# A change to a kernel

A Trainium2 kernel in Tile. Each change is traced through the code before it is run; then its result is given, and at the end why.

## The inputs

From the reference program:

~~~python
D_MODEL = 1024
BATCH = 1
SEQ = 512
DEPTH = 1
MIX_WIDTH = D_MODEL
SSM_WIDTH = MIX_WIDTH // 2
ATTN_WIDTH = MIX_WIDTH - SSM_WIDTH
SSM_GROUP = 16
SSM_GROUPS = SSM_WIDTH // SSM_GROUP
SSM_STATE = 64
HEAD_DIM = 64
N_HEADS = ATTN_WIDTH // HEAD_DIM
IDX_HEADS = 8
IDX_DIM = 64
TOPK_MAX = 256
QBLOCK = 32
NUM_BUCKETS = 32
MAX_DISTANCE = 128
EPS = 1e-6
DT_MIN = 1e-3
DT_MAX = 1e-1
SPLITS = (SSM_WIDTH, SSM_WIDTH, ATTN_WIDTH, ATTN_WIDTH, ATTN_WIDTH, ATTN_WIDTH,
          IDX_HEADS * IDX_DIM, IDX_DIM, IDX_HEADS)
IN_WIDTH = 2 * SSM_WIDTH + 4 * ATTN_WIDTH + IDX_HEADS * IDX_DIM + IDX_DIM + IDX_HEADS
kernel_name = "hybrid_s5_dsa_parallel_heads"
~~~

The reference program's inputs, by name, type and shape:

~~~text
x: float32 [1, 512, 1024]
c: float32 [1, 1024]
rel_bias: float32 [32, 8]
norm_g: float32 [1, 1024]
w_ada: float32 [1, 1024, 3072]
b_ada: float32 [1, 3072]
w_in: float32 [1, 1024, 3656]
q_gain: float32 [1, 64]
k_gain: float32 [1, 64]
a_re: float32 [1, 32, 64]
a_im: float32 [1, 32, 64]
log_dt: float32 [1, 32]
b_re: float32 [1, 32, 64, 16]
b_im: float32 [1, 32, 64, 16]
c_re: float32 [1, 32, 16, 64]
c_im: float32 [1, 32, 16, 64]
d_skip: float32 [1, 512]
w_glu: float32 [1, 512, 512]
b_glu: float32 [1, 512]
w_out: float32 [1, 1024, 1024]
~~~

## The kernel

This version passes the check below. Parts that the changes do not touch are left out, as marked.

~~~python
import bisect
import math
from contextlib import ExitStack
import numpy as np
import concourse.bass as bass
import concourse.tile as tile
from concourse import mybir
from concourse._compat import with_exitstack
F32 = mybir.dt.float32
F32R = mybir.dt.float32r
BF16 = mybir.dt.bfloat16
I32 = mybir.dt.int32
AF = mybir.ActivationFunctionType
ALU = mybir.AluOpType
AX = mybir.AxisListType
def _rearrange(arr, pattern, sizes):
    def parse(side):
        out, group = [], None
        for w in side.replace("(", " ( ").replace(")", " ) ").split():
            if w == "(":
                group = []
            elif w == ")":
# ... lines 23 to 29 left out
    left, right = (parse(s) for s in pattern.split("->"))
# ... lines 31 to 40 left out
class View:
    def __init__(self, base, arr, chain, dtype):
        self.base, self.arr, self.chain, self.dtype = base, arr, chain, dtype
    shape = property(lambda self: self.arr.shape)
    def _step(self, arr, fn, dtype=None):
        return View(self.base, arr, self.chain + (fn,), dtype or self.dtype)
    def __getitem__(self, key):
        return self._step(self.arr[key], lambda x: x[key])
    def rearrange(self, pattern, **sizes):
        return self._step(_rearrange(self.arr, pattern, sizes), lambda x: x.rearrange(pattern, **sizes))
    def unsqueeze(self, axis):
        return self._step(np.expand_dims(self.arr, axis), lambda x: x.unsqueeze(axis))
    def to_broadcast(self, shape):
        return self._step(np.broadcast_to(self.arr, shape), lambda x: x.to_broadcast(shape))
    def bitcast(self, dtype):
        return self._step(self.arr, lambda x: x.bitcast(dtype), dtype)
    def raw(self, shape, fn):
        return self._step(np.broadcast_to(np.int8(0), shape), fn)
    def real(self):
        x = self.base.made
        for fn in self.chain:
            x = fn(x)
        return x
class Tile(View):
    def __init__(self, plan, pool, name, shape, dtype):
        super().__init__(self, np.broadcast_to(np.int8(0), tuple(shape)), (), dtype)
        self.pool, self.name, self.made, self.slot = pool, name, None, None
        self.writer, self.readers, self.users = None, [], []
        self.left = 0
class Op:
    __slots__ = ("n", "ways", "reads", "writes", "deps", "succ", "stage", "prio", "wait", "ready", "need")
ACT_SETS = {AF.Silu: "silu", AF.Sin: "silu", AF.Sqrt: "sqrt", AF.Exp: "exp", AF.Tanh: "exp",
            AF.Gelu_apprx_tanh: "gelu"}
def _free(v):
    return int(np.prod(v.shape[1:])) if isinstance(v, View) else 1
def _cost(eng, method, args, kw):
    vs = [a for a in list(args) + list(kw.values()) if isinstance(a, View)]
    out = kw.get("out", args[0] if args else None)
    ps = any(v.base.pool == "psum" for v in vs)
    n = max(_free(v) for v in vs)
    if eng == "PE":
        if method == "transpose":
            return 0.84 * args[2].shape[1] + 1
        lhs, rhs = args[1], args[2]
# ... lines 85 to 96 left out
        if method in ("tensor_copy", "tensor_scalar", "tensor_scalar_mul") and not ps:
# ... lines 98 to 102 left out
    if eng == "POOL":
        if method == "memset":
            return 100 + 0.6 * n
        if method == "tensor_scalar":
            return 162 + 0.832 * n + 83 * any(isinstance(a, View) for a in args[2:])
        if method == "tensor_copy":
            return 150 + 3.3 * n
        if method in ("iota", "affine_select"):
            return 140 + 0.85 * n
        bc = any(0 in v.arr.strides[1:] and len(v.chain) > 0 and v.base.arr.size != v.arr.size for v in vs)
        return 148 + (2.1 if bc else 1.667) * n
    return 50
class Plan:
    LAT = 110
    LAT_PE = 170
    def __init__(self, slots, stages, window, keep):
        self.slots, self.stages, self.window, self.keep = slots, stages, window, keep
        self.ops, self.stage = [], None
        self.count = {}
    def tile(self, pool, name, shape, dtype=F32, early=False):
        t = Tile(self, pool, name, shape, dtype)
        t.early = early
        return t
    def record(self, ways):
        op = Op()
        op.n, op.ways, op.stage = len(self.ops), ways, self.stage
        eng, method, args, kw = ways[0]
        out = [args[0] if "out" not in kw else kw["out"]]
        if "accum_out" in kw:
            out.append(kw["accum_out"])
        if method == "tensor_tensor_reduce":
            out.append(args[7])
        w = []
        for v in out:
            if isinstance(v, View) and v.base not in w:
                w.append(v.base)
        r = []
        for v in list(args) + list(kw.values()):
            if isinstance(v, View) and not any(v is o for o in out) and v.base not in r:
                r.append(v.base)
        op.reads, op.writes, op.deps, op.succ = r, w, set(), []
        for t in r:
            if t.writer is None:
                raise ValueError(f"{t.name} is read before it is written")
            op.deps.add(t.writer)
        for t in w:
            if t.writer is not None:
                op.deps.add(t.writer)
            op.deps.update(t.readers)
            t.writer, t.readers = op.n, []
        for t in r:
            if t not in w:
                t.readers.append(op.n)
        for t in set(r) | set(w):
            t.users.append(op.n)
        op.deps.discard(op.n)
        self.count[op.stage] = self.count.get(op.stage, 0) + 1
        self.ops.append(op)
    def schedule(self):
        ops, seen, held = self.ops, {}, []
        for op in ops:
            t0, span = self.stages[op.stage]
            i = seen[op.stage] = seen.get(op.stage, -1) + 1
            op.prio = t0 + span * i / self.count[op.stage]
            op.wait, op.ready, op.need = len(op.deps), 0.0, []
            for d in op.deps:
                ops[d].succ.append(op.n)
        for op in ops:
            for t in op.writes:
                if t.users[0] == op.n and t.pool in self.slots:
                    t.left = len(t.users)
                    (held if t.early else op.need).append(t)
        engines = ("PE", "DVE", "ACT", "POOL", "SP")
        free = dict.fromkeys(engines, 0.0)
        hw = dma = 0.0
        slots = {p: [(0.0, s) for s in range(k)] for p, k in self.slots.items()}
        for t in held:
            t.slot = slots[t.pool].pop(0)[1]
        avail = {e: [] for e in engines}
        end, order, table = [0.0] * len(ops), [], None
        pending = sorted(range(len(ops)), key=lambda n: ops[n].prio)
        done, front = [False] * len(ops), 0
        def enter(op):
            for e, *_ in op.ways:
                avail[e].append(op)
        for op in ops:
            if not op.wait:
                enter(op)
        costs = {}
        want = {p: sorted(o.prio for o in ops for t in o.need if t.pool == p) for p in self.slots}
        while len(order) < len(ops):
            while done[pending[front]]:
                front += 1
            limit = ops[pending[front]].prio + self.window
            pick = None
            for e in engines:
                here = free[e]
                for op in avail[e]:
                    if op.need:
                        if op.prio > limit:
                            continue
                        r, ok = op.ready, True
                        for p in {t.pool for t in op.need}:
                            k = sum(t.pool == p for t in op.need)
                            ahead = min(self.keep[p], bisect.bisect_left(want[p], op.prio))
                            if len(slots[p]) < k + ahead:
                                ok = False
                                break
                            r = max(r, sorted(slots[p])[k - 1][0])
                        if not ok:
                            continue
                    else:
                        r = op.ready
                    start = max(r, here)
# ... lines 217 to 226 left out
                    if len(op.ways) > 1:
                        fin = {}
                        for w in op.ways:
                            c = costs.get((op.n, w[0]))
                            if c is None:
                                c = costs[op.n, w[0]] = _cost(*w)
                            fin[w[0]] = max(r, free[w[0]]) + c
                        if fin[e] > min(fin.values()) + 350:
                            continue
                    pick = (key, e, op, start)
            if pick is None:
                left = [o for o in ops if not done[o.n]]
                raise RuntimeError("no instruction can be placed: " + str(
                    [(o.n, o.stage, o.ways[0][1], [t.name for t in o.need]) for o in left[:12]])
                    + str({p: len(v) for p, v in slots.items()}))
            _, e, op, start = pick
            way = next(w for w in op.ways if w[0] == e)
            for t in op.need:
                del want[t.pool][bisect.bisect_left(want[t.pool], op.prio)]
                best = min(slots[t.pool])
                slots[t.pool].remove(best)
                t.slot = best[1]
            if e == "SP":
                v = next(a for a in list(way[2]) + list(way[3].values()) if isinstance(a, View))
                size = v.arr.size * (2 if v.dtype == BF16 else 4)
                hw = max(hw, start) + 450
                free[e] = start + 60
                dma = max(dma, hw + 900) + size / 335.0
                fin = dma + 900
            else:
                c = costs.get((op.n, e))
                if c is None:
                    c = _cost(*way)
                if e == "ACT":
# ... lines 261 to 271 left out
            for n in op.succ:
                o = ops[n]
                o.ready = max(o.ready, fin)
                o.wait -= 1
                if not o.wait:
                    enter(o)
            for t in set(op.reads) | set(op.writes):
# ... lines 279 to 284 left out
    def issue(self, order, engines, make):
        for op, (eng, method, args, kw) in order:
            for t in op.writes:
                if t.made is None:
                    t.made = make(t)
            val = lambda a: a.real() if isinstance(a, View) else a
            getattr(engines[eng], method)(*[val(a) for a in args], **{k: val(a) for k, a in kw.items()})
class Eng:
    def __init__(self, plan, name):
        self._plan, self._name = plan, name
    def __getattr__(self, method):
        return lambda *a, **k: self._plan.record([(self._name, method, a, k)])
SEQ, D = 512, 1024
NK = D // 128
HEADS, HD = 8, 64
EPS = 1e-6
MAGIC = 1.5 * 2.0 ** 23
BIG = 1e30
TWO_PI = 2.0 * math.pi
LN2_HI = 0.693359375
LN2_LO = -2.12194440e-4
SIN_SCALE = 6.283185
SLOTS = {"t2": 66, "raw": 4, "ws": 8, "w2": 4, "psum": 8, "m8": 8}
BYTES = {"t2": 2048, "raw": 4096, "ws": 4096, "w2": 2560, "m8": 32}
KEEP = {"t2": 10, "raw": 1, "ws": 2, "w2": 2, "psum": 2, "m8": 2}
WINDOW = 60.0
STAGES = {
# ... lines 312 to 325 left out
def _two_pi_parts():
    c1 = np.float32(6.28125)
    r = TWO_PI - float(c1)
    c2 = (np.array(r, np.float32).view(np.uint32) & np.uint32(0xFFFFE000)).view(np.float32)
    return float(c1), float(c2), float(np.float32(r - float(c2)))
def bucket_rows():
    dist = np.maximum(511 - np.arange(640), 0)
    big = 16 + (np.log(np.maximum(dist, 1).astype(np.float32) / np.float32(16))
                / np.float32(math.log(8)) * np.float32(16)).astype(np.int32)
    b = np.where(dist < 16, dist, np.minimum(big, 31))
    return (np.arange(32)[:, None] == b[None, :]).astype(np.float32)
def record(P, a, out):
    V, S, G, T, N = (Eng(P, e) for e in ("DVE", "ACT", "POOL", "PE", "SP"))
    def stage(name):
        P.stage = name
    def t2(name, dtype=F32, shape=(128, 512)):
        return P.tile("t2", name, shape, dtype)
    def bank(name):
        return P.tile("psum", name, (128, 512))
    def small(name, shape, dtype=F32):
        return P.tile("const", name, shape, dtype)
    def f(v):
        return v.bitcast(F32)
    def hi(dst, src, only="APV"):
        ways = [("ACT", "activation", (dst, src, AF.Copy), {}),
                ("POOL", "tensor_scalar", (dst, src, 1.0, 1.0), dict(op0=ALU.mult, op1=ALU.mult)),
                ("DVE", "tensor_copy", (dst, src), {})]
        P.record([w for w in ways if w[0][0].replace("D", "V") in only])
    def tt(op, dst, x, y, only="VP"):
        ways = [("DVE", "tensor_tensor", (dst, x, y), dict(op=op)), ("POOL", "tensor_tensor", (dst, x, y), dict(op=op))]
        P.record([w for w in ways if w[0][0].replace("D", "V") in only])
    def lo(dst, src, h):
        tt(ALU.subtract, dst, src, f(h))
    def evac(dst, src):
        P.record([("ACT", "activation", (dst, src, AF.Copy), {}), ("DVE", "tensor_copy", (dst, src), {})])
    def mm3(o, lh, ll, rh, rl, first, last):
        T.matmul(o, lh, rh, start=first, stop=False)
        T.matmul(o, lh, rl, start=False, stop=False)
        T.matmul(o, ll, rh, start=False, stop=last)
# ... lines 365 to 367 left out
    w_ada = a["w_ada"][0].rearrange("(k p) n -> p k n", p=128)
# ... lines 369 to 371 left out
    ident = small("ident", [128, 128])
    G.memset(ident, 1.0)
    G.affine_select(out=ident, in_=ident, pattern=[[1, 128]], compare_op=ALU.is_equal,
                    fill=0.0, base=0, channel_multiplier=-1)
# ... lines 376 to 380 left out
    pc = bank("pc")
    T.transpose(pc[:, 0:8], cs, ident[0:8, 0:8])
    cpad = small("cpad", [128, 8, 32])
    G.memset(cpad, 0.0)
    V.tensor_copy(cpad[:, :, 0], pc[:, 0:8])
    stage("x")
    xt = []
    for j in range(4):
        for hf in range(2):
            xj = t2(f"x{j}{hf}")
            N.dma_start(xj, xv[:, j, hf * 512:(hf + 1) * 512])
            xt.append(xj)
    ss = small("ss", [128, 8])
    for j in range(4):
        for hf in range(2):
            junk = t2("junk")
            S.activation(junk, xt[2 * j + hf], AF.Square, accum_out=ss[:, 2 * j + hf:2 * j + hf + 1])
    ms = small("ms", [128, 4])
    ssv = ss.rearrange("p (j h) -> p j h", h=2)
    V.tensor_add(ms, ssv[:, :, 0], ssv[:, :, 1])
    V.tensor_scalar(ms, ms, 1.0 / D, EPS, op0=ALU.mult, op1=ALU.add)
    def rsqrt(dst, src, shape, nm):
        r, t = small(nm + "_s", shape), small(nm + "_t", shape)
        S.activation(r, src, AF.Sqrt)
        V.reciprocal(dst, r)
        V.tensor_mul(t, dst, dst)
        V.tensor_mul(t, t, src)
        V.tensor_scalar(t, t, -0.5, 1.5, op0=ALU.mult, op1=ALU.add)
        V.tensor_mul(dst, dst, t)
    rstd = small("rstd", [128, 4])
    rsqrt(rstd, ms, [128, 4], "rs")
    for hf in range(2):
        for j in range(4):
            xj = xt[2 * j + hf]
            P.record([("DVE", "tensor_scalar", (xj, xj, rstd[:, j:j + 1], None), dict(op0=ALU.mult)),
                      ("POOL", "tensor_scalar", (xj, xj, rstd[:, j:j + 1], 1.0), dict(op0=ALU.mult, op1=ALU.mult)),
                      ("ACT", "activation", (xj, xj, AF.Copy), dict(scale=rstd[:, j:j + 1]))])
    stage("cols")
    stg = small("stg", [128, 128])
    ld2 = small("ld2", [48, 2])
    G.memset(stg, 0.0)
    N.dma_start(stg[48:72, :], a["b_ada"][0].rearrange("(r p) -> r p", p=128))
    N.dma_start(stg[72:80, :], a["norm_g"][0].rearrange("(r p) -> r p", p=128))
    N.dma_start(stg[80:84, :], a["b_glu"][0].rearrange("(r p) -> r p", p=128))
    N.dma_start(stg[0:16, :], a["a_re"][0].rearrange("(m h) p -> m (h p)", h=2))
    N.dma_start(stg[16:32, :], a["a_im"][0].rearrange("(m h) p -> m (h p)", h=2))
    N.dma_start(ld2[32:48, :], a["log_dt"][0].rearrange("(m h) -> m h", h=2))
    for r in range(4):
        N.dma_start(stg[84:100, 32 * r:32 * r + 32], a["d_skip"][0].rearrange("(m c) -> m c", c=32))
    for r, nm in ((100, "q_gain"), (101, "k_gain")):
        for h in range(2):
            N.dma_start(stg[r:r + 1, h * 64:(h + 1) * 64], a[nm])
    V.tensor_copy(stg[32:48, :].rearrange("m (h p) -> m h p", h=2),
                  ld2[32:48, :].unsqueeze(2).to_broadcast([16, 2, 64]))
    pst = bank("pst")
    T.transpose(pst[:, 0:128], stg, ident)
    pcol = small("pcol", [128, 104])
    V.tensor_copy(pcol, pst[:, 0:104])
    ar, ai, ldt = pcol[:, 0:16], pcol[:, 16:32], pcol[:, 32:48]
    b_sh, b_sc, gcol = pcol[:, 48:56], pcol[:, 56:64], pcol[:, 72:80]
    bglu, dsk = pcol[:, 80:84], pcol[:, 84:100]
    gains = small("gains", [128, 2])
    V.tensor_scalar_mul(gains[:, 0:1], pcol[:, 100:101], -0.125)
    V.tensor_copy(gains[:, 1:2], pcol[:, 101:102])
    hbglu = small("hbglu", [128, 4])
    V.tensor_scalar_mul(hbglu, bglu, 0.5)
    stage("mod0")
    hT_hi, hT_lo = [], []
    p_idx = [P.tile("psum", f"pi{o}", (128, 512), early=True) for o in range(5)]
    for b, (k0, nk) in enumerate(((0, 1), (1, 1), (2, 2), (4, 2), (6, 2))):
        stage(f"mod{b}")
        w = 128 * nk
        pm = bank("pm")
        for kk in range(0, NK, 2 // nk):
            wa = t2("wa", shape=(128, 2 // nk, 2, w))
            for e in range(2 // nk):
                N.dma_start(wa[:, e], w_ada[:, kk + e, 0:2048].rearrange("p (s n) -> p s n", s=2)
                            [:, :, 128 * k0:128 * k0 + w])
            for e in range(2 // nk):
                g = (kk + e) % 4
                T.matmul(pm[32 * g:32 * g + 32, 0:2 * w], cpad[:, kk + e, :],
                         wa[:, e].rearrange("p s n -> p (s n)"), start=(kk + e < 4), stop=(kk + e >= 4))
        rr = t2("modrow", shape=(128, 2 * w))
        evac(rr, pm[:, 0:2 * w])
        pmt = bank("pmt")
        for i in range(2 * nk):
            T.transpose(pmt[:, i * 128:(i + 1) * 128], rr[:, i * 128:(i + 1) * 128], ident)
        m4 = small(f"m4{b}", [128, 2, nk])
        V.tensor_reduce(m4, pmt[:, 0:2 * w].rearrange("p (s i g r) -> p s i g r", s=2, g=4, r=32)[:, :, :, :, 0],
                        axis=AX.X, op=ALU.add)
        Ac, Bc = small(f"Ac{b}", [128, nk]), small(f"Bc{b}", [128, nk])
        V.tensor_add(Bc, m4[:, 0], b_sh[:, k0:k0 + nk])
        V.tensor_add(Ac, m4[:, 1], b_sc[:, k0:k0 + nk])
        V.scalar_tensor_tensor(Ac, Ac, 1.0, gcol[:, k0:k0 + nk], op0=ALU.add, op1=ALU.mult)
        for k in range(k0, k0 + nk):
# ... lines 476 to 486 left out
            wr = P.tile("raw", "wr", [128, 584], F32)
            N.dma_start(wr, w_in[:, k, 3072:3656])
            wh, wl = P.tile("ws", "wh", [128, 584], F32R), P.tile("ws", "wl", [128, 584], F32R)
# ... lines 490 to 505 left out
    G.affine_select(out=causal, in_=causal, pattern=[[-1, 128]], compare_op=ALU.is_ge,
                    fill=-BIG, base=0, channel_multiplier=1)
# ... lines 508 to 517 left out
    G.iota(nrow, pattern=[[1, 128]], base=0, channel_multiplier=0, allow_small_or_imprecise_dtypes=True)
# ... lines 519 to 523 left out
    serial = [0]
    def st(shape=(128, 16), dtype=F32):
        serial[0] += 1
        return small(f"st{serial[0]}", shape, dtype)
    def exp_exact(src):
        k, r, q, e = st(), st(), st(), st(dtype=I32)
        V.tensor_scalar(k, src, 1.0 / math.log(2.0), MAGIC, op0=ALU.mult, op1=ALU.add)
        V.tensor_scalar(k, k, MAGIC, None, op0=ALU.subtract)
# ... lines 532 to 536 left out
        V.tensor_scalar(q, q, 1.0, None, op0=ALU.add)
# ... lines 538 to 542 left out
    are = st()
# ... lines 544 to 548 left out
    V.tensor_scalar(kq, kq, MAGIC, None, op0=ALU.subtract)
# ... lines 550 to 561 left out
    def cmul(orr, oi, xr, xi, yr, yi, shape):
        t1, t3 = st(shape), st(shape)
        V.tensor_mul(t1, xi, yi)
        V.tensor_mul(orr, xr, yr)
        V.tensor_sub(orr, orr, t1)
        V.tensor_mul(t3, xi, yr)
        V.tensor_mul(oi, xr, yi)
        V.tensor_add(oi, oi, t3)
# ... lines 570 to 591 left out
    V.tensor_scalar(tq, f4, MAGIC, MAGIC, op0=ALU.add, op1=ALU.subtract)
    V.tensor_sub(f4, f4, tq)
    Bm, Cm = [], []
    for nm in ("b_re", "b_im"):
        bt = t2(nm + "_t", shape=(128, 16, 16))
        N.dma_start(bt, a[nm][0].rearrange("(m h) p c -> (h p) m c", h=2))
        Bm.append(bt)
    for nm in ("c_re", "c_im"):
        cl = t2(nm + "_l", shape=(128, 4, 64))
        N.dma_start(cl, a[nm][0].rearrange("(r g) c p -> (g c) r p", r=4))
        pcm = bank("pcm")
        cd = t2("cd", shape=(128, 4, 2, 64))
        V.tensor_copy(cd, cl.unsqueeze(2).to_broadcast([128, 4, 2, 64]))
        for r in range(4):
            T.transpose(pcm[:, r * 128:(r + 1) * 128], cd[:, r].rearrange("p a b -> p (a b)"), ident)
        ct = small(nm + "_t", [128, 16, 16])
        pv_ = pcm.rearrange("p (m h c) -> p m h c", h=2, c=16)
        for h in range(2):
            evac(ct[64 * h:64 * h + 64], pv_[64 * h:64 * h + 64, :, h, :])
        Cm.append(ct)
    def bc(col):
        return col.unsqueeze(2).to_broadcast([128, 16, 16])
    Bbr, Bbi, tb = st((128, 16, 16)), st((128, 16, 16)), t2("tb", shape=(128, 16, 16))
    V.tensor_mul(Bbr, Bm[0], bc(cfr))
# ... lines 616 to 621 left out
    HALVES = [(slice(64 * h, 64 * h + 64), slice(16 * h, 16 * h + 16)) for h in range(2)]
    def cprod(Xr, Xi, q, nd, nm, dst, neg):
        sh = [128, 4, nd, 16]
        xr = Xr[:, 4 * q:4 * q + 4].unsqueeze(2).to_broadcast(sh)
        xi = Xi[:, 4 * q:4 * q + 4].unsqueeze(2).to_broadcast(sh)
        pr_ = Pr[:, 0:nd, 4 * q:4 * q + 4].rearrange("p d m -> p m d").unsqueeze(3).to_broadcast(sh)
        pi_ = Pi[:, 0:nd, 4 * q:4 * q + 4].rearrange("p d m -> p m d").unsqueeze(3).to_broadcast(sh)
        o = [t2(nm + f"o{e}", shape=(128, 4, nd, 16)) for e in range(2)]
        t = [t2(nm + f"t{e}", shape=(128, 4, nd, 16)) for e in range(2)]
        for e in range(2):
            G.memset(dst[e], 0.0)
        tt(ALU.mult, o[0], xr, pr_)
        tt(ALU.mult, t[0], xi, pi_)
        tt(ALU.mult, o[1], xi, pr_)
        tt(ALU.mult, t[1], xr, pi_)
        for p_, c_ in HALVES:
            tt(ALU.subtract, dst[0][p_, :, :, c_], o[0][p_], t[0][p_])
            if neg:
                V.scalar_tensor_tensor(dst[1][p_, :, :, c_], o[1][p_], -1.0, t[1][p_],
                                       op0=ALU.mult, op1=ALU.subtract)
            else:
                tt(ALU.add, dst[1][p_, :, :, c_], o[1][p_], t[1][p_])
    Q = (128, 4, 128)
    def tables(q):
        stage(f"tab{q}")
        xa, xk = t2("xa", shape=Q), t2("xk", shape=Q)
        tt(ALU.mult, xa, f4[:, 4 * q:4 * q + 4].unsqueeze(2).to_broadcast(list(Q)),
           nrow.unsqueeze(1).to_broadcast(list(Q)))
        V.tensor_scalar(xk, xa, MAGIC, MAGIC, op0=ALU.add, op1=ALU.subtract)
        tt(ALU.subtract, xa, xa, xk)
        s_, c_ = t2(f"sin{q}", shape=Q), t2(f"cos{q}", shape=Q)
        S.activation(s_, xa, AF.Sin, scale=SIN_SCALE)
        S.activation(xk, xa, AF.Abs)
        S.activation(c_, xk, AF.Sin, scale=-SIN_SCALE, bias=hpi)
        CS[q] = (c_, s_)
        pw_ = [t2(f"padw{e}", shape=(128, 4, 4, 32)) for e in range(2)]
        cprod(Bbr, Bbi, q, 4, "bw", pw_, False)
        for e in range(2):
            pt_ = bank("ptw")
            for m in range(4):
                T.transpose(pt_[:, m * 128:(m + 1) * 128], pw_[e][:, m].rearrange("p d c -> p (d c)"), ident)
            W1[q, e] = t2(f"w1_{e}{q}")
            evac(W1[q, e], pt_)
        w2 = [P.tile("w2", f"w2_{e}{q}", [128, 4, 5, 32]) for e in range(2)]
        cprod(Cm[0], Cm[1], q, 5, "cw", w2, True)
        W2[q] = w2
        bb = [t2(f"bb{e}", shape=(128, 4, 4, 32)) for e in range(2)]
        for e, src in ((0, Bbr), (1, Bbi)):
            G.memset(bb[e], 0.0)
            for p_, c_ in HALVES:
                hi(bb[e][p_, :, :, c_], src[p_, 4 * q:4 * q + 4].unsqueeze(2).to_broadcast([64, 4, 4, 16]), "AV")
        pK = bank("pK")
        for m in range(4):
            o = pK[:, m * 128:(m + 1) * 128]
            for e in range(2):
                T.matmul(o, bb[e][:, m].rearrange("p j c -> p (j c)"),
                         w2[e][:, m, 0:4].rearrange("p d c -> p (d c)"), start=(e == 0), stop=(e == 1))
        Tt = t2(f"T{q}", shape=Q)
        G.memset(Tt, 0.0)
# ... lines 681 to 683 left out
            evac(Tt[r, :, (3 - jj) * 32:128], pKv[r, :, 0:(jj + 1) * 32])
        for m in range(4):
            V.scalar_tensor_tensor(Tt[:, m], flip, dsk[:, 4 * q + m:4 * q + m + 1], Tt[:, m],
                                   op0=ALU.mult, op1=ALU.add)
        TT[q] = Tt
    stage("idx")
    KH, KL = t2("KH", F32R), t2("KL", F32R)
    pk = p_idx[4]
    for h in range(2):
        evac(KH[64 * h:64 * h + 64], pk[0:64])
    for h in range(2):
        V.tensor_sub(KL[64 * h:64 * h + 64], pk[0:64], f(KH[0:64]))
    wix = t2("wix")
    S.activation(wix[64:72], pk[64:72], AF.Copy, scale=float(np.float32(8) ** -0.5))
    pw = bank("pw")
    wcol = small("wcol", [128, 4, 8])
    for i in range(1, 4):
        T.transpose(pw[:, i * 8:(i + 1) * 8], wix[64:72, i * 128:(i + 1) * 128], ident[64:72, 64:72])
    V.tensor_copy(wcol[:, 1:4], pw[:, 8:32].rearrange("p (i h) -> p i h", h=8))
    qix = []
    for o in range(4):
        s0, s1, src = t2(f"qi{o}_0", F32R), t2(f"qi{o}_1", F32R), p_idx[o]
        evac(s0[0:64], src[0:64])
        evac(s1[64:128], src[64:128])
        V.tensor_sub(s0[64:128], src[0:64], f(s0[0:64]))
        V.tensor_sub(s1[0:64], src[64:128], f(s1[64:128]))
        qix += [s0, s1]
    stage("rel")
    acc = {}
    for ti in range(1, 4):
        W = 128 * (ti + 1)
        acc[ti] = t2(f"acc{ti}")
        for h in range(HEADS):
            pr = bank("pr")
            T.matmul(pr[:, :W], qix[h][:, ti * 128:(ti + 1) * 128], KH[:, :W], start=True, stop=False)
            T.matmul(pr[:, :W], qix[h][:, ti * 128:(ti + 1) * 128], KL[:, :W], start=False, stop=True)
            rl = t2("rl")
# ... lines 721 to 730 left out
    for r in range(16):
        for ti in range(1, 4):
            W = 128 * (ti + 1)
            if r == 0:
                work[ti] = t2(f"work{ti}")
            m8 = P.tile("m8", "m8", [128, 8], F32)
            src = acc[ti] if r == 0 else work[ti]
            V.max(m8, src[:, :W])
            V.match_replace(work[ti][:, :W], m8, src[:, :W], -3e38)
    for ti in range(1, 4):
        W = 128 * (ti + 1)
        masks[ti] = small(f"mask{ti}", [128, W], BF16)
        V.tensor_scalar(masks[ti], work[ti][:, :W], -2e38, BIG, op0=ALU.is_gt, op1=ALU.mult)
    def block(cols):
        us = []
        for u in range(2):
            wr = P.tile("raw", "wr4", [128, 4, 2, 128], F32)
            if cols[1] == cols[0] + 128:
                N.dma_start(wr.rearrange("p k s n -> p k (s n)"), w_in[:, 4 * u:4 * u + 4, cols[0]:cols[0] + 256])
            else:
                for s_, c0 in enumerate(cols):
                    N.dma_start(wr[:, :, s_, :], w_in[:, 4 * u:4 * u + 4, c0:c0 + 128])
            wh, wl = P.tile("ws", "wh4", [128, 4, 2, 128], F32R), P.tile("ws", "wl4", [128, 4, 2, 128], F32R)
            hi(wh, wr)
            lo(wl, wr, wh)
            us.append((wh, wl))
        return us
    def proj_ch(cols, done):
        us = block(cols)
        for s_ in range(2):
            p = bank("pp")
            for k in range(NK):
                wh, wl = us[k // 4]
                mm3(p, wh[:, k % 4, s_, :], wl[:, k % 4, s_, :], hT_hi[k], hT_lo[k], k == 0, k == NK - 1)
            done(s_, p)
    def proj_tok(c0, pairs, lhs, done):
        us = block((c0, c0 + 128))
        for b_, pair in enumerate(pairs):
            p = bank("pt")
            for e, j in enumerate(pair):
                for k in range(NK):
                    wh, wl = us[k // 4]
                    mm3(p[:, e * 256:(e + 1) * 256], lhs(hT_hi[k], j), lhs(hT_lo[k], j),
                        wh[:, k % 4].rearrange("p s n -> p (s n)"), wl[:, k % 4].rearrange("p s n -> p (s n)"),
                        k == 0, k == NK - 1)
            done(b_, p)
    UQ, zt_q = {}, {}
    def u_half(hf):
        stage(f"u{hf}")
        for q in (2 * hf, 2 * hf + 1):
            UQ[q] = t2(f"ur{q}", shape=(128, 4, 4, 32))
        def done(b_, p):
            for e in range(2):
                evac(UQ[2 * hf + e][:, :, 2 * b_:2 * b_ + 2, :],
                     p.rearrange("n (j q m c) -> n q m j c", j=2, q=2, m=4)[:, e])
        proj_tok(256 * hf, ((3, 2), (1, 0)), lambda h, j: h[:, j::4], done)
    def ssm_quad(q):
        stage(f"ssm{q}")
        pu = bank("pu")
        for m in range(4):
            T.transpose(pu[:, m * 128:(m + 1) * 128], UQ[q][:, m].rearrange("p a b -> p (a b)"), ident)
        U = t2("U", shape=Q)
        evac(U.rearrange("p a b -> p (a b)"), pu)
# ... lines 794 to 825 left out
        py = bank("py")
# ... lines 827 to 842 left out
    def qk_proj(i):
        stage(f"qk{i}")
        def done(s_, p):
            t, sq = t2(f"qk{i}{s_}"), t2("sq")
            evac(t, p)
            S.activation(sq, p, AF.Square)
            T.matmul(psq[32 * i:32 * i + 32, :], blk[:, s_, :], sq, start=(s_ == 0), stop=(s_ == 1))
            qk[i, s_] = t
        proj_ch((1024 + 128 * i, 1536 + 128 * i), done)
    v_t = {}
    def v_half(hf):
        stage(f"v{hf}")
        def done(b_, p):
            v_t[hf, b_] = t2(f"v{hf}{b_}")
            evac(v_t[hf, b_], p)
        proj_tok(2048 + 256 * hf, ((0, 1), (2, 3)), lambda h, i: h[:, i * 128:(i + 1) * 128], done)
    msq, rqk = small("msq", [128, 4, 4, 4]), small("rqk", [128, 4, 4, 4])
    def norms():
        stage("norm")
        nsq = t2("nsq")
        V.tensor_scalar(nsq, psq, 1.0 / HD, EPS, op0=ALU.mult, op1=ALU.add)
        pn = bank("pn")
        for ti in range(4):
            T.transpose(pn[:, ti * 128:(ti + 1) * 128], nsq[:, ti * 128:(ti + 1) * 128], ident)
        V.tensor_copy(msq, pn.rearrange("p (t i r) -> p t i r", t=4, i=4)[:, :, :, 0:4])
        rsqrt(rqk, msq, [128, 4, 4, 4], "rq")
    bd, bskew = P.tile("dram", "bd", [8, 640]), P.tile("dram", "bskew", [8, 128 * 385])
    def bias_rows():
        stage("bias")
        oh, oh2, rb = t2("oh", shape=(32, 512)), t2("oh2", shape=(32, 128)), small("rb", [32, 8])
        N.dma_start(oh, a["bucket"][:, 0:512])
        N.dma_start(oh2, a["bucket"][:, 512:640])
        N.dma_start(rb, a["rel_bias"])
        pb, pb2 = bank("pb"), bank("pb2")
        T.matmul(pb[0:8, :], rb, oh, start=True, stop=True)
        T.matmul(pb2[0:8, 0:128], rb, oh2, start=True, stop=True)
        brow, brow2 = t2("brow", shape=(8, 512)), t2("brow2", shape=(8, 128))
        V.tensor_scalar_mul(brow, pb[0:8, :], -1.0)
        V.tensor_scalar_mul(brow2, pb2[0:8, 0:128], -1.0)
        N.dma_start(bd[:, 0:512], brow)
        N.dma_start(bd[:, 512:640], brow2)
        N.dma_start(bskew.rearrange("h (p n) -> h p n", n=385)[:, :, 0:384],
                    bd.raw((8, 128, 384), lambda t: bass.AP(tensor=t.tensor, offset=t.offset + 256,
                                                            ap=[[640, 8], [0, 128], [1, 384]])))
    szt = {}
    def z_proj(n, c0):
        stage(f"z{n}")
        def done(s_, p):
            szt[c0 + 128 * s_] = t2(f"sz{c0}{s_}")
            S.activation(szt[c0 + 128 * s_], p, AF.Silu)
        proj_ch((c0, c0 + 128), done)
    y_hi, y_lo = [None] * 8, [None] * 8
    po_, sums_ = {}, {}
    def split_y(kt, y):
        y_hi[kt], y_lo[kt] = t2(f"yh{kt}", F32R), t2(f"yl{kt}", F32R)
        hi(y_hi[kt], y)
        lo(y_lo[kt], y, y_hi[kt])
    def attention(i):
        stage(f"at{i}")
        qs, ks_, nrm = [None, None], [None, None], []
        for s_ in range(2):
            pbx = bank("pbx")
            for ti in range(4):
                for h in range(2):
                    T.matmul(pbx[64 * h:64 * h + 64, ti * 128:(ti + 1) * 128],
                             rqk[:, ti, i, 2 * s_ + h:2 * s_ + h + 1].to_broadcast([128, 64]), ident,
                             start=True, stop=True)
            t = qk[i, s_]
            V.scalar_tensor_tensor(t, t, gains[:, s_:s_ + 1], pbx, op0=ALU.mult, op1=ALU.mult)
            nrm.append(t)
        qn, kn = nrm
        kl = t2("kl", F32R)
        for h in range(2):
            r = slice(64 * h, 64 * h + 64)
            o = slice(64 - 64 * h, 128 - 64 * h)
            qs[h], ks_[h] = t2(f"qs{h}", F32R), t2(f"ks{h}", F32R)
            hi(qs[h][r], qn[r])
            lo(qs[h][o], qn[r], qs[h][r])
            hi(ks_[h][r], kn[r])
            hi(ks_[h][o], kn[r])
        for h in range(2):
            r = slice(64 * h, 64 * h + 64)
            lo(kl[r], kn[r], ks_[h][r])
        Gt = []
        for h in range(2):
            g, hd = t2(f"G{h}"), 2 * i + h
            N.dma_start(g[:, 0:256], bd.raw((128, 256), lambda t, hd=hd: bass.AP(
                tensor=t.tensor, offset=t.offset + hd * 640, ap=[[0, 128], [1, 256]])))
            N.dma_start(g[:, 256:512], bskew.raw((128, 256), lambda t, hd=hd: bass.AP(
                tensor=t.tensor, offset=t.offset + hd * 128 * 385 + 127, ap=[[384, 128], [1, 256]])))
            Gt.append(g)
        sums, po = small(f"sums{i}", [128, 4, 2]), bank("po")
        for ti in range(4):
            W = 128 * (ti + 1)
            ts_ = slice(ti * 128, ti * 128 + 128)
            for h in range(2):
                r, hd = slice(64 * h, 64 * h + 64), 2 * i + h
                pl = bank("pl")
                T.matmul(pl[:, :W], qs[h][:, ts_], ks_[h][:, :W], start=True, stop=False)
                T.matmul(pl[:, :W], qs[h][r, ts_], kl[r, :W], start=False, stop=False)
                T.matmul(pl[:, :W], identb, masks[ti][:, :W], start=False, stop=True)
                lg, nm = t2("lg"), P.tile("m8", "nm", [128, 1], F32)
# ... lines 945 to 973 left out
    def unit2(src, c0, u):
        wr = P.tile("raw", "wr2", [128, 2, 512], F32)
        N.dma_start(wr, src[:, 2 * u:2 * u + 2, c0:c0 + 512])
        wh, wl = P.tile("ws", "wh2", [128, 2, 512], F32R), P.tile("ws", "wl2", [128, 2, 512], F32R)
        hi(wh, wr)
        lo(wl, wr, wh)
        return wh, wl
# ... lines 981 to 1002 left out
    def gate_rows():
        stage("gate")
        for hf in range(2):
# ... lines 1006 to 1008 left out
            for kk in range(NK):
                if kk % 2 == 0:
                    wa = P.tile("raw", "wag", [128, 2, 512], F32)
# ... lines 1012 to 1058 left out
def hybrid_kernel(ctx: ExitStack, tc, a, out, taps=None):
    nc = tc.nc
    P = Plan(SLOTS, STAGES, WINDOW, KEEP)
    record(P, a, out)
    order = P.schedule()
    const = ctx.enter_context(tc.tile_pool(name="const", bufs=1))
    slot = ctx.enter_context(tc.tile_pool(name="slot", bufs=1))
    psum = ctx.enter_context(tc.tile_pool(name="psum", bufs=1, space=bass.MemoryType.PSUM))
    dram = ctx.enter_context(tc.tile_pool(name="dram", bufs=1, space=bass.MemoryType.DRAM))
    ctx.enter_context(tc.manual_schedule())
    made = [0]
    def make(t):
        made[0] += 1
        name = f"{t.name}_{made[0]}"
        if t.pool in ("const", "dram"):
            return {"const": const, "dram": dram}[t.pool].tile(list(t.arr.shape), t.dtype, name=name)
        return (psum if t.pool == "psum" else slot).tile(list(t.arr.shape), t.dtype, name=name,
                                                         tag=f"{t.pool}{t.slot}")
    P.issue(order, {"DVE": nc.vector, "ACT": nc.scalar, "POOL": nc.gpsimd, "PE": nc.tensor, "SP": nc.sync}, make)
    return P
_INS = ["x", "c", "rel_bias", "norm_g", "w_ada", "b_ada", "w_in", "q_gain", "k_gain", "a_re", "a_im",
        "log_dt", "b_re", "b_im", "c_re", "c_im", "d_skip", "w_glu", "b_glu", "w_out"]
_OUTS = [((1, 512, 1024), "float32")]
def kernel(**inputs):
# ... lines 1083 to 1086 left out
    for name in _INS + ["bucket"]:
        v = bucket_rows() if name == "bucket" else np.ascontiguousarray(inputs[name])
        arrays[f"in_{name}_dram"] = v
        aps[name] = nc.dram_tensor(f"in_{name}_dram", v.shape, mybir.dt.from_np(v.dtype),
                                   kind="ExternalInput").ap()
    outs = [nc.dram_tensor(f"out_{i}_dram", s, mybir.dt.from_np(np.dtype(d)), kind="ExternalOutput").ap()
# ... lines 1093 to 1098 left out
~~~

## The check

Each version is built for the chip and then run in the instruction-level simulator with its race detector on. The run must end, and the outputs must be finite and agree with the reference within bounds. A version can fail by a data race, a semaphore race, a deadlock, NaN or inf, wrong values, a read of memory that it has not written, or a refusal by the build. The simulator fills memory that was never written with NaN and refuses most reads of bytes that still belong to an earlier tile. Tile gives a tile its slot at its first write; tiles of one tag take their slots in the order in which the code first writes them, while other ready work may be reordered; a deadlock over slots is found when the kernel is built.

## Change 1, to the kernel above

~~~diff
--- before.py
+++ after.py
@@ -65,8 +65,8 @@
     def __init__(self, plan, pool, name, shape, dtype):
         super().__init__(self, np.broadcast_to(np.int8(0), tuple(shape)), (), dtype)
         self.pool, self.name, self.made, self.slot = pool, name, None, None
-        self.writer, self.readers, self.users = None, [], []
-        self.left = 0
+        self.writers, self.base_writer, self.readers, self.users = [], None, [], []
+        self.left, self.parts = 0, False
 class Op:
     __slots__ = ("n", "ways", "reads", "writes", "deps", "succ", "stage", "prio", "wait", "ready", "need")
 ACT_SETS = {AF.Silu: "silu", AF.Sin: "silu", AF.Sqrt: "sqrt", AF.Exp: "exp", AF.Tanh: "exp",
@@ -119,9 +119,9 @@
         self.slots, self.stages, self.window, self.keep = slots, stages, window, keep
         self.ops, self.stage = [], None
         self.count = {}
-    def tile(self, pool, name, shape, dtype=F32, early=False):
+    def tile(self, pool, name, shape, dtype=F32, early=False, parts=False):
         t = Tile(self, pool, name, shape, dtype)
-        t.early = early
+        t.early, t.parts = early, parts
         return t
     def record(self, ways):
         op = Op()
@@ -142,14 +142,19 @@
                 r.append(v.base)
         op.reads, op.writes, op.deps, op.succ = r, w, set(), []
         for t in r:
-            if t.writer is None:
+            if t.base_writer is None and not t.writers:
                 raise ValueError(f"{t.name} is read before it is written")
-            op.deps.add(t.writer)
+            op.deps.update(t.writers)
+            op.deps.add(t.base_writer)
         for t in w:
-            if t.writer is not None:
-                op.deps.add(t.writer)
+            op.deps.add(t.base_writer)
             op.deps.update(t.readers)
-            t.writer, t.readers = op.n, []
+            if t.parts and t not in r and method != "memset":
+                t.writers.append(op.n)
+            else:
+                op.deps.update(t.writers)
+                t.writers, t.base_writer, t.readers = [], op.n, []
+        op.deps.discard(None)
         for t in r:
             if t not in w:
                 t.readers.append(op.n)
@@ -159,7 +164,7 @@
         self.count[op.stage] = self.count.get(op.stage, 0) + 1
         self.ops.append(op)
     def schedule(self):
-        ops, seen, held = self.ops, {}, []
+        ops, seen, held, rank = self.ops, {}, [], {}
         for op in ops:
             t0, span = self.stages[op.stage]
             i = seen[op.stage] = seen.get(op.stage, -1) + 1
@@ -169,9 +174,16 @@
                 ops[d].succ.append(op.n)
         for op in ops:
             for t in op.writes:
-                if t.users[0] == op.n and t.pool in self.slots:
-                    t.left = len(t.users)
-                    (held if t.early else op.need).append(t)
+                if t.pool in self.slots:
+                    if t.users[0] == op.n:
+                        t.left = len(t.users)
+                        if t.early:
+                            held.append(t)
+                        else:
+                            rank.setdefault(t.pool, []).append(op.prio)
+                            t.prio = op.prio
+                    if not t.early and (t.users[0] == op.n or t.parts):
+                        op.need.append(t)
         engines = ("PE", "DVE", "ACT", "POOL", "SP")
         free = dict.fromkeys(engines, 0.0)
         hw = dma = 0.0
@@ -189,7 +201,7 @@
             if not op.wait:
                 enter(op)
         costs = {}
-        want = {p: sorted(o.prio for o in ops for t in o.need if t.pool == p) for p in self.slots}
+        want = {p: sorted(rank.get(p, [])) for p in self.slots}
         while len(order) < len(ops):
             while done[pending[front]]:
                 front += 1
@@ -198,6 +210,8 @@
             for e in engines:
                 here = free[e]
                 for op in avail[e]:
+                    if op.need:
+                        op.need = [t for t in op.need if t.slot is None]
                     if op.need:
                         if op.prio > limit:
                             continue
@@ -242,7 +256,7 @@
             _, e, op, start = pick
             way = next(w for w in op.ways if w[0] == e)
             for t in op.need:
-                del want[t.pool][bisect.bisect_left(want[t.pool], op.prio)]
+                del want[t.pool][bisect.bisect_left(want[t.pool], t.prio)]
                 best = min(slots[t.pool])
                 slots[t.pool].remove(best)
                 t.slot = best[1]
@@ -338,12 +352,12 @@
     V, S, G, T, N = (Eng(P, e) for e in ("DVE", "ACT", "POOL", "PE", "SP"))
     def stage(name):
         P.stage = name
-    def t2(name, dtype=F32, shape=(128, 512)):
-        return P.tile("t2", name, shape, dtype)
+    def t2(name, dtype=F32, shape=(128, 512), parts=False):
+        return P.tile("t2", name, shape, dtype, parts=parts)
     def bank(name):
         return P.tile("psum", name, (128, 512))
-    def small(name, shape, dtype=F32):
-        return P.tile("const", name, shape, dtype)
+    def small(name, shape, dtype=F32, parts=False):
+        return P.tile("const", name, shape, dtype, parts=parts)
     def f(v):
         return v.bitcast(F32)
     def hi(dst, src, only="APV"):
@@ -390,7 +404,7 @@
             xj = t2(f"x{j}{hf}")
             N.dma_start(xj, xv[:, j, hf * 512:(hf + 1) * 512])
             xt.append(xj)
-    ss = small("ss", [128, 8])
+    ss = small("ss", [128, 8], parts=True)
     for j in range(4):
         for hf in range(2):
             junk = t2("junk")
@@ -416,26 +430,25 @@
                       ("POOL", "tensor_scalar", (xj, xj, rstd[:, j:j + 1], 1.0), dict(op0=ALU.mult, op1=ALU.mult)),
                       ("ACT", "activation", (xj, xj, AF.Copy), dict(scale=rstd[:, j:j + 1]))])
     stage("cols")
-    stg = small("stg", [128, 128])
+    stg = small("stg", [102, 128], parts=True)
     ld2 = small("ld2", [48, 2])
-    G.memset(stg, 0.0)
     N.dma_start(stg[48:72, :], a["b_ada"][0].rearrange("(r p) -> r p", p=128))
     N.dma_start(stg[72:80, :], a["norm_g"][0].rearrange("(r p) -> r p", p=128))
-    N.dma_start(stg[80:84, :], a["b_glu"][0].rearrange("(r p) -> r p", p=128))
+    N.dma_start(ld2[32:48, :], a["log_dt"][0].rearrange("(m h) -> m h", h=2))
     N.dma_start(stg[0:16, :], a["a_re"][0].rearrange("(m h) p -> m (h p)", h=2))
     N.dma_start(stg[16:32, :], a["a_im"][0].rearrange("(m h) p -> m (h p)", h=2))
-    N.dma_start(ld2[32:48, :], a["log_dt"][0].rearrange("(m h) -> m h", h=2))
-    for r in range(4):
-        N.dma_start(stg[84:100, 32 * r:32 * r + 32], a["d_skip"][0].rearrange("(m c) -> m c", c=32))
+    N.dma_start(stg[80:84, :], a["b_glu"][0].rearrange("(r p) -> r p", p=128))
+    N.dma_start(stg[84:100, :].rearrange("m (r c) -> m r c", r=4),
+                a["d_skip"][0].rearrange("(m c) -> m c", c=32).unsqueeze(1).to_broadcast([16, 4, 32]))
     for r, nm in ((100, "q_gain"), (101, "k_gain")):
-        for h in range(2):
-            N.dma_start(stg[r:r + 1, h * 64:(h + 1) * 64], a[nm])
+        N.dma_start(stg[r:r + 1, :].rearrange("o (h c) -> o h c", h=2),
+                    a[nm].unsqueeze(1).to_broadcast([1, 2, 64]))
     V.tensor_copy(stg[32:48, :].rearrange("m (h p) -> m h p", h=2),
                   ld2[32:48, :].unsqueeze(2).to_broadcast([16, 2, 64]))
     pst = bank("pst")
-    T.transpose(pst[:, 0:128], stg, ident)
-    pcol = small("pcol", [128, 104])
-    V.tensor_copy(pcol, pst[:, 0:104])
+    T.transpose(pst[:, 0:102], stg, ident[0:102, 0:102])
+    pcol = small("pcol", [128, 102])
+    V.tensor_copy(pcol, pst[:, 0:102])
     ar, ai, ldt = pcol[:, 0:16], pcol[:, 16:32], pcol[:, 32:48]
     b_sh, b_sc, gcol = pcol[:, 48:56], pcol[:, 56:64], pcol[:, 72:80]
     bglu, dsk = pcol[:, 80:84], pcol[:, 84:100]
@@ -452,7 +465,7 @@
         w = 128 * nk
         pm = bank("pm")
         for kk in range(0, NK, 2 // nk):
-            wa = t2("wa", shape=(128, 2 // nk, 2, w))
+            wa = t2("wa", shape=(128, 2 // nk, 2, w), parts=True)
             for e in range(2 // nk):
                 N.dma_start(wa[:, e], w_ada[:, kk + e, 0:2048].rearrange("p (s n) -> p s n", s=2)
                             [:, :, 128 * k0:128 * k0 + w])
@@ -604,7 +617,7 @@
         V.tensor_copy(cd, cl.unsqueeze(2).to_broadcast([128, 4, 2, 64]))
         for r in range(4):
             T.transpose(pcm[:, r * 128:(r + 1) * 128], cd[:, r].rearrange("p a b -> p (a b)"), ident)
-        ct = small(nm + "_t", [128, 16, 16])
+        ct = small(nm + "_t", [128, 16, 16], parts=True)
         pv_ = pcm.rearrange("p (m h c) -> p m h c", h=2, c=16)
         for h in range(2):
             evac(ct[64 * h:64 * h + 64], pv_[64 * h:64 * h + 64, :, h, :])
@@ -654,7 +667,7 @@
         S.activation(xk, xa, AF.Abs)
         S.activation(c_, xk, AF.Sin, scale=-SIN_SCALE, bias=hpi)
         CS[q] = (c_, s_)
-        pw_ = [t2(f"padw{e}", shape=(128, 4, 4, 32)) for e in range(2)]
+        pw_ = [t2(f"padw{e}", shape=(128, 4, 4, 32), parts=True) for e in range(2)]
         cprod(Bbr, Bbi, q, 4, "bw", pw_, False)
         for e in range(2):
             pt_ = bank("ptw")
@@ -662,10 +675,10 @@
                 T.transpose(pt_[:, m * 128:(m + 1) * 128], pw_[e][:, m].rearrange("p d c -> p (d c)"), ident)
             W1[q, e] = t2(f"w1_{e}{q}")
             evac(W1[q, e], pt_)
-        w2 = [P.tile("w2", f"w2_{e}{q}", [128, 4, 5, 32]) for e in range(2)]
+        w2 = [P.tile("w2", f"w2_{e}{q}", [128, 4, 5, 32], parts=True) for e in range(2)]
         cprod(Cm[0], Cm[1], q, 5, "cw", w2, True)
         W2[q] = w2
-        bb = [t2(f"bb{e}", shape=(128, 4, 4, 32)) for e in range(2)]
+        bb = [t2(f"bb{e}", shape=(128, 4, 4, 32), parts=True) for e in range(2)]
         for e, src in ((0, Bbr), (1, Bbi)):
             G.memset(bb[e], 0.0)
             for p_, c_ in HALVES:
@@ -687,7 +700,7 @@
                                    op0=ALU.mult, op1=ALU.add)
         TT[q] = Tt
     stage("idx")
-    KH, KL = t2("KH", F32R), t2("KL", F32R)
+    KH, KL = t2("KH", F32R, parts=True), t2("KL", F32R, parts=True)
     pk = p_idx[4]
     for h in range(2):
         evac(KH[64 * h:64 * h + 64], pk[0:64])
@@ -702,7 +715,7 @@
     V.tensor_copy(wcol[:, 1:4], pw[:, 8:32].rearrange("p (i h) -> p i h", h=8))
     qix = []
     for o in range(4):
-        s0, s1, src = t2(f"qi{o}_0", F32R), t2(f"qi{o}_1", F32R), p_idx[o]
+        s0, s1, src = t2(f"qi{o}_0", F32R, parts=True), t2(f"qi{o}_1", F32R, parts=True), p_idx[o]
         evac(s0[0:64], src[0:64])
         evac(s1[64:128], src[64:128])
         V.tensor_sub(s0[64:128], src[0:64], f(s0[0:64]))
@@ -744,7 +757,7 @@
     def block(cols):
         us = []
         for u in range(2):
-            wr = P.tile("raw", "wr4", [128, 4, 2, 128], F32)
+            wr = P.tile("raw", "wr4", [128, 4, 2, 128], F32, parts=True)
             if cols[1] == cols[0] + 128:
                 N.dma_start(wr.rearrange("p k s n -> p k (s n)"), w_in[:, 4 * u:4 * u + 4, cols[0]:cols[0] + 256])
             else:
@@ -778,7 +791,7 @@
     def u_half(hf):
         stage(f"u{hf}")
         for q in (2 * hf, 2 * hf + 1):
-            UQ[q] = t2(f"ur{q}", shape=(128, 4, 4, 32))
+            UQ[q] = t2(f"ur{q}", shape=(128, 4, 4, 32), parts=True)
         def done(b_, p):
             for e in range(2):
                 evac(UQ[2 * hf + e][:, :, 2 * b_:2 * b_ + 2, :],
@@ -866,7 +879,7 @@
             T.transpose(pn[:, ti * 128:(ti + 1) * 128], nsq[:, ti * 128:(ti + 1) * 128], ident)
         V.tensor_copy(msq, pn.rearrange("p (t i r) -> p t i r", t=4, i=4)[:, :, :, 0:4])
         rsqrt(rqk, msq, [128, 4, 4, 4], "rq")
-    bd, bskew = P.tile("dram", "bd", [8, 640]), P.tile("dram", "bskew", [8, 128 * 385])
+    bd, bskew = P.tile("dram", "bd", [8, 640], parts=True), P.tile("dram", "bskew", [8, 128 * 385])
     def bias_rows():
         stage("bias")
         oh, oh2, rb = t2("oh", shape=(32, 512)), t2("oh2", shape=(32, 128)), small("rb", [32, 8])
@@ -911,11 +924,11 @@
             V.scalar_tensor_tensor(t, t, gains[:, s_:s_ + 1], pbx, op0=ALU.mult, op1=ALU.mult)
             nrm.append(t)
         qn, kn = nrm
-        kl = t2("kl", F32R)
+        kl = t2("kl", F32R, parts=True)
         for h in range(2):
             r = slice(64 * h, 64 * h + 64)
             o = slice(64 - 64 * h, 128 - 64 * h)
-            qs[h], ks_[h] = t2(f"qs{h}", F32R), t2(f"ks{h}", F32R)
+            qs[h], ks_[h] = t2(f"qs{h}", F32R, parts=True), t2(f"ks{h}", F32R, parts=True)
             hi(qs[h][r], qn[r])
             lo(qs[h][o], qn[r], qs[h][r])
             hi(ks_[h][r], kn[r])
@@ -925,7 +938,7 @@
             lo(kl[r], kn[r], ks_[h][r])
         Gt = []
         for h in range(2):
-            g, hd = t2(f"G{h}"), 2 * i + h
+            g, hd = t2(f"G{h}", parts=True), 2 * i + h
             N.dma_start(g[:, 0:256], bd.raw((128, 256), lambda t, hd=hd: bass.AP(
                 tensor=t.tensor, offset=t.offset + hd * 640, ap=[[0, 128], [1, 256]])))
             N.dma_start(g[:, 256:512], bskew.raw((128, 256), lambda t, hd=hd: bass.AP(
~~~

### Trace

1. Inventory, in diff order.
 - `Tile.__init__`: `writer` becomes `writers` and `base_writer`; `parts` is added.
 - `Plan.tile`: new `parts` argument.
 - `record`: dependency rules for reads and writes.
 - `schedule`: `need` now holds part tiles for every writer; `rank` and `t.prio` are new; `want` is built from `rank`; `need` is pruned; `want` is deleted by `t.prio`.
 - `t2` and `small`: pass `parts`.
 - `ss`: parts.
 - `stg`: shape [102, 128], parts, memset removed, DMAs reordered, two broadcast DMA forms; `pst` 102 columns, `pcol` [128, 102].
 - Parts on `wa`, `ct`, `padw`, `w2`, `bb`, `KH`, `KL`, `qi`, `wr4`, `UQ`, `bd`, `kl`, `qs`, `ks`, `G`.

2. Read rule. `op.deps.update(t.writers)` and `op.deps.add(t.base_writer)` give every reader all part writers recorded since the last full writer, plus that writer. Can None survive into `ops[d].succ`? `op.deps.discard(None)` follows the write loop and precedes scheduling. The error test still fires only when neither kind of writer exists.

3. Write rule, on `padw0` with q=0. `G.memset(dst[e], 0.0)` has method "memset", so it takes the else branch and becomes `base_writer`. The two half writes from `HALVES` each add `base_writer` and append to `writers`, with no edge between them. Their regions are partitions 0:64, columns 0:16 and partitions 64:128, columns 16:32, hence disjoint. The transposes depend on all three. Could a half be placed before the memset? The `base_writer` edge prevents it. `w2` and `bb` have the same shape.

4. Writers that also read their own tile. `V.tensor_sub(s0[64:128], src[0:64], f(s0[0:64]))`: the third operand is a different View with base s0, so `t in r`. The read rule adds the evac of `s0[0:64]`, then the else branch makes the subtraction the base writer. `lo(qs[h][o], qn[r], qs[h][r])` goes the same way. `KL` is written from `f(KH[0:64])`, and `KH` carries both evacs as dependencies. Order is kept.

5. A write after a read. `readers` is not cleared by a part write. Does that lose an edge? It only keeps more: the next part writer also waits for the old readers, and a full writer waits for readers and writers before it clears both. Nothing is lost.

6. Slots, on a two-part `wa` (nk=1, two DMAs). Both DMAs put the tile in `need`; only the first recorded sets `t.left`, adds to `rank` and sets `t.prio`. If the second is picked first, it deletes `t.prio` from `want`, an exact entry made by `rank`, and sets `t.slot`. When the first is examined, `op.need = [t for t in op.need if t.slot is None]` empties it. One slot, one deletion. Between examination and pick no slot changes, so `need` is current at the pick. `left` counts all users, and both DMAs and both matmuls are in `users`.

7. Can `need` starve? A later part writer has priority above its own tile's `want` entry, so it may count itself among `ahead` and be refused; the first part writer has no such extra count and faces the old test. In `UQ` (four part writers over two tiles, two per tile) a later writer may take the slot early, but it passes the `KEEP` reserve and the `limit` test first. Total demand is unchanged: 66 slots of t2, 8 banks minus 5 held early. Placement is a heuristic whose result cannot be computed from print, so a residual risk of "no instruction can be placed" remains, with no line that forces it.

8. A pruned part writer ignores the slot's free time in its estimated start. Does that reach the chip? That time models cost and so steers the pick order, but it reserves no slot. A slot re-enters the pool after its old users are placed, and the new tile's writers are picked after that. Lines 279 to 284 of `schedule` are left out, so the form in which `order` is returned is not printed. On pick order, each old access precedes the new tile's first write in issue.

9. Synchronisation. Do the removed plan edges remove semaphore waits? `issue` only calls engine methods; the edges set program order, and Tile generates the waits from tile accesses. Disjoint parts were not protected by plan edges before the change either.

10. PSUM banks: `evac(KH[...], pk[0:64])` twice, possibly on ACT and DVE, both reading one bank and quadrants 0 and 1. The Trainium skill's PSUM page states that two engines on one bank × quadrant collide, read against read included. The plan edge between these two is gone; it was an issue order only. Both operands are views of the one tile `p_idx[4]`, and Tile orders any same-bank pair of two engines within a tensor, so the pair stays serial.

11. `stg` coverage without the memset. Rows 0:16 `a_re`, 16:32 `a_im`, 32:48 the `tensor_copy` from `ld2`, 48:72 `b_ada` (3072/128 = 24 rows), 72:80 `norm_g` (8), 80:84 `b_glu` (512/128 = 4), 84:100 `d_skip`, 100 and 101 the gains. The sum is 102 rows, each over 128 columns (4×32 and 2×64 for the broadcasts). Any hole would carry NaN through the transpose; there is none.

12. Broadcast DMAs. `d_skip` becomes [16, 32], then [16, 1, 32], then [16, 4, 32]; the destination is [16, 4, 32], with dim 0 as partitions and later steps inside the row. `a[nm]` matched a [1, 64] destination before, so it becomes [1, 2, 64] against [1, 2, 64]. The Trainium skill's DMA page allows a source to repeat and forbids only a destination that names an element more than once; each destination element is named once. Last dims are contiguous and dtypes match.

13. Transpose: input [102, 128], identity [102, 102], output [128, 102], fp32. Identity rows match the contraction of 102. `pcol` is read up to `pcol[:, 101:102]`, its last column. Columns 102 and 103 were zero padding with no printed reader. `ld2[32:48]` is fully written before the copy, by its plan edge.

14. `ss`: eight activations write distinct columns through `accum_out`, which `record` counts as an output; `V.tensor_add` reads through `ssv`, whose base is `ss`, so it depends on all eight.

15. `bd`: the two DMAs cover 0:512 and 512:640; the `bskew` DMA reads through `raw`, whose base is `bd`, so both precede it. `G` columns 0:256 and 256:512, `wr4` by `s_`, and the `ct` and `kl` partition halves are each covered completely before their readers.

16. Weighing. No printed access lacks a writer or an order. The riskiest new access is the transpose of `stg` without its memset, closed by the 102-row count and by `op.deps.update(t.writers)`. Next is slot assignment by whichever part writer comes first, closed by the pruning line. What remains open is the heuristic's placement and the hidden schedule lines. The forecast is a pass.

Verdict before the run: it passes the check (chance of passing: 87 in 100).

### Result

The version passed the check.

## Why change 1 passed

A near version deadlocked:

~~~text
DeadlockException: Deadlock detected!
Tile wr4_71_228 (needed by I-229, InstDMACopy from kernel.py::296) is waiting for a slot of tag 'raw2' of pool 'slot' (bufs=1); all of that tag's slots are held by wr4_69_224.
If the tiles on a line above must be live at the same time, raise bufs= for their tag or give some of them another tag.
  line 1097, in kernel: with tile.TileContext(nc) as tc:
~~~

From that version to this one (the hunks that bear on the fault; one other is left out):

~~~diff
--- before.py
+++ after.py
@@ -165,5 +165,5 @@
         self.ops.append(op)
     def schedule(self):
-        ops, seen, held = self.ops, {}, []
+        ops, seen, held, rank = self.ops, {}, [], {}
         for op in ops:
             t0, span = self.stages[op.stage]
@@ -175,7 +175,14 @@
         for op in ops:
             for t in op.writes:
-                if t.users[0] == op.n and t.pool in self.slots:
-                    t.left = len(t.users)
-                    (held if t.early else op.need).append(t)
+                if t.pool in self.slots:
+                    if t.users[0] == op.n:
+                        t.left = len(t.users)
+                        if t.early:
+                            held.append(t)
+                        else:
+                            rank.setdefault(t.pool, []).append(op.prio)
+                            t.prio = op.prio
+                    if not t.early and (t.users[0] == op.n or t.parts):
+                        op.need.append(t)
         engines = ("PE", "DVE", "ACT", "POOL", "SP")
         free = dict.fromkeys(engines, 0.0)
@@ -195,5 +202,5 @@
                 enter(op)
         costs = {}
-        want = {p: sorted(o.prio for o in ops for t in o.need if t.pool == p) for p in self.slots}
+        want = {p: sorted(rank.get(p, [])) for p in self.slots}
         while len(order) < len(ops):
             while done[pending[front]]:
@@ -204,4 +211,6 @@
                 here = free[e]
                 for op in avail[e]:
+                    if op.need:
+                        op.need = [t for t in op.need if t.slot is None]
                     if op.need:
                         if op.prio > limit:
@@ -248,5 +257,5 @@
             way = next(w for w in op.ways if w[0] == e)
             for t in op.need:
-                del want[t.pool][bisect.bisect_left(want[t.pool], op.prio)]
+                del want[t.pool][bisect.bisect_left(want[t.pool], t.prio)]
                 best = min(slots[t.pool])
                 slots[t.pool].remove(best)
~~~

The easiest place to break was slot taking. Before, a later writer of a tile depended on the earlier one, so the op with `t.users[0] == op.n` was always picked first. With `parts=True` that edge is gone: in `block`, with non-adjacent `cols`, the two DMAs into one `wr4` are unordered.

In the near version only the first recorded writer carried the tile in `need`. The other could be picked with no slot reserved. The slot number came later, when the first was picked, but `issue` runs after scheduling and makes the tile at whichever writer stands first in `order`. That writer could precede the last users of the slot's old tile. The message fits: `wr4_71_228` needs tag `raw2` at I-229 while `wr4_69_224` holds it. It names I-229; that this is the second recorded DMA is likely.

Here `if not t.early and (t.users[0] == op.n or t.parts)` gives every part writer the need, so whichever is picked first takes the slot. `op.need = [t for t in op.need if t.slot is None]` stops a second taking. `rank` and `t.prio` keep one `want` entry per tile, deleted by its own value. The deciding rule, from the text under The check and the message: a tile takes its slot at its first write and waits for it while a one-buffer tag is held, which deadlocks when the holder's last users can only run after that write.

The trace in hindsight. Step 6 decided it: either `wa` DMA may take the slot, one deletion follows, and the other writer's `need` empties. Step 16 credits only the pruning line for this; the enlarged `need` condition is what keeps an unreserved write out. Steps 8 and 9 leave out that the removed writer edge used to keep the slot-taking writer first in `order`.

Step 8's claim that a slot returns after its old users are placed rests on the left-out lines of `schedule`. Step 12's [1, 64] source is inferred from the old DMA. The pass settles step 7's doubt that placement might stop, and that the slot order and broadcast DMAs build and run in the simulator. Chip behaviour is not run.

To carry over. When a hand-written scheduler drops the edges between writers of disjoint parts of a tile, check that whichever writer is picked first reserves the slot, exactly once, because the tile takes its slot at the first write in issue order.
